# A change to a kernel

A Trainium2 kernel in raw Bass. Each change is traced through the code before it is run; then its result is given, and at the end why.

## The inputs

From the reference program:

~~~python
D_MODEL = 1024
BATCH = 1
SEQ = 256
DEPTH = 2
HEAD_DIM = 64
N_HEADS = D_MODEL // HEAD_DIM
D_MIX = N_HEADS * HEAD_DIM
H_A = N_HEADS // 2
H_B = N_HEADS - H_A
H_C = N_HEADS // 2
H_D = N_HEADS - H_C
D_FF = 256 * ((8 * D_MODEL + 3 * 256 - 1) // (3 * 256))
FFN_RES_WEIGHT = 0.5
Q_BLOCK = 128
MOBA_BLOCK = 256
MOBA_TOPK = 3
MOBA_Q_BLOCK = 64
DILATED_BRANCHES = ((128, 1), (512, 4), (2048, 16))
ROPE_THETA = 10000.0
RMS_EPS = 1e-6
N_EVEN = (DEPTH + 1) // 2
N_ODD = DEPTH // 2
DEPTH_2 = 1
NORM_EPS = 1e-6
PLE_DIM = 256
RW_HEADS = 8
RW_HEAD_DIM = 64
RW_WIDTH = RW_HEADS * RW_HEAD_DIM
RW_DECAY_LORA = 64
RW_ICLR_LORA = 64
RW_GATE_LORA = 128
RW_GN_EPS = 64e-5
RW_COLS = 3 * RW_WIDTH + 2 * RW_DECAY_LORA + 2 * RW_ICLR_LORA + RW_GATE_LORA
MLA_HEADS = 8
MLA_NOPE_DIM = 64
MLA_ROPE_DIM = 32
MLA_V_DIM = 64
MLA_QK_DIM = MLA_NOPE_DIM + MLA_ROPE_DIM
MLA_Q_RANK = 256
MLA_KV_RANK = 128
MLA_COLS = MLA_Q_RANK + MLA_KV_RANK + MLA_ROPE_DIM
N_BRANCHES = 2
def setup_inputs(seed=0):
    out = dict(first_inputs(seed))
    for name, value in second_inputs(seed + 1).items():
        if name != "x":
            out[name + "_2"] = value
    return out
def setup_inputs(seed=0):
    import zlib
    import numpy as np
    out = dict(_drawn_inputs(seed))
    spreads = {}
    factors = {'norm_ffn1': 2.891,
     'g_q_b': 7.936,
     'g_k_b': 8.0,
     'b_f': 3.716,
     'g_q_c': 6.557,
     'g_k_c': 6.888,
     'g_q_d': 8.0,
     'g_k_d': 8.0,
     'norm_ffn2': 3.442,
     'rw_w2_2': 64.0,
     'rw_a0_2': 3.967,
     'rw_k_k_2': 28.072,
     'rw_k_a_2': 8.646,
     'rw_gn_w_2': 26.584,
     'rw_gn_b_2': 64.0,
     'mla_g_qa_2': 8.0,
     'mla_g_kva_2': 5.497,
     'g_ple_2': 63.96,
     'rw_r_k_2': 5.367,
     'g_ffn_2': 8.0,
     'peer_u_2': 2.873}
    for name, (base, spread) in spreads.items():
        noise = np.random.default_rng([zlib.crc32(name.encode()), seed]).standard_normal(out[name].shape)
        drawn = base * np.exp(spread * noise) if base else spread * noise
        out[name] = __import__('jax').numpy.asarray(drawn.astype(out[name].dtype))
    for name, factor in factors.items():
        out[name] = (out[name] * factor).astype(out[name].dtype)
    return out
~~~

## The kernel

This version passes the check below. Parts that the changes do not touch are left out, as marked.

~~~python
from contextlib import ExitStack
import concourse.bass as bass
import numpy as np
from concourse import mybir
F32 = mybir.dt.float32
U32 = mybir.dt.uint32
F32R = mybir.dt.float32r
I32 = mybir.dt.int32
ACT = mybir.ActivationFunctionType
ALU = mybir.AluOpType
AX = mybir.AxisListType
P = 128
T = 256
D = 1024
KC = D // P
HD = 64
# ... lines 17 to 108 left out
def build(nc, A, out):
    ctx = ExitStack()
    with ctx:
        sb = lambda name, shape, dt=F32: ctx.enter_context(nc.sbuf_tensor(name + "_sb", shape, dt))
        sem = lambda name: ctx.enter_context(nc.semaphore(name))
        xT = sb("xT", [P, KC, T])
        xn_at = nc.sbuf_base
        xn = sb("xn", [P, KC, T])
        sq_at = nc.sbuf_base
# ... lines 118 to 121 left out
        vec = sb("vec", [P, NVEC])
        rstd = sb("rstd", [P, T])
        std = sb("std", [P, T])
        sgate = sb("sgate", [P, 2, T])
        hT = sb("hT", [P, 2, T])
        small = sb("small", [P, 256])
        ARENA = 28416
        arena_at = nc.sbuf_base
        arena = sb("arena", [P, ARENA])
        bank = [ctx.enter_context(nc.psum_tensor(f"bank{b}", [P, 512], F32)) for b in range(8)]
        def view(at, *shape, dt=None):
            n = int(np.prod(shape))
            assert at + n <= ARENA
            v = arena[:, at : at + n]
            if dt is not None:
                v = v.bitcast(dt)
            names = "abcde"[: len(shape)]
            if len(shape) == 1:
                return v
            return v.rearrange(f"p ({' '.join(names)}) -> p {' '.join(names)}", **{n_: s for n_, s in zip(names[1:], shape[1:])})
        C = lambda name, w, off=0: con[:, CON[name] + off : CON[name] + off + w]
        V = lambda name, c=0: vec[:, VEC[name] + c : VEC[name] + c + 1]
        ident = C("ident", P)
        eps = lambda j: C("eps", 1, j)
        loaded_x, loaded_c, loaded_v = sem("loaded_x"), sem("loaded_c"), sem("loaded_v")
        slot_loaded = [sem(f"slot{i}_loaded") for i in range(RING)]
        slot_free = sem("slot_free")
        sq_ready, xn_ready = sem("sq_ready"), sem("xn_ready")
        x_ready, y_ready = sem("x_ready"), sem("y_ready")
        gu_ready, silu_ready, h_ready = sem("gu_ready"), sem("silu_ready"), sem("h_ready")
        scaled = sem("scaled")
        full = [sem(f"bank{b}_full") for b in range(8)]
        free = [sem(f"bank{b}_free") for b in range(8)]
        dve_done, act_done, pool_done = sem("dve_done"), sem("act_done"), sem("pool_done")
        named = {}
        def S(name):
            if name not in named:
                named[name] = sem(name)
            return named[name]
        SCALE = {0: 0.125, 1: 0.125, 2: 96.0 ** -0.5}
# ... lines 162 to 169 stand in the diff
        whi = lambda f, kind, g: parts[:, PAIR[kind, half_of(f, g)] :][:, 0:2048]
        wlo = lambda f, kind, g: parts[:, PAIR[kind, half_of(f, g)] + 2048 :][:, 0:2048]
        HH = fast("h_high", [P, 2, T], arena_at + 4 * 20480)
        HL = fast("h_low", [P, 2, T], arena_at + 4 * 20992)
        FFN_SLOTS = 3 * GROUPS
        QKV_SLOTS = 12
        IN2_SLOTS = 9
        IN2_FIRST = 4
        IN2_ORDER = (8, 7, 6, 2, 3, 0, 1, 4, 5)
        SPLIT0, _split = {}, 0
        for _phase, _count in ((("ffn", 0), FFN_SLOTS), (("qkv", 0), QKV_SLOTS), (("ffn", 1), FFN_SLOTS),
                               (("ffn", 2), FFN_SLOTS), (("qkv", 1), QKV_SLOTS), (("ffn", 3), FFN_SLOTS),
                               (("in2", 0), IN2_FIRST), (("in2", 1), IN2_SLOTS - IN2_FIRST)):
            SPLIT0[_phase] = _split
# ... lines 184 to 189 stand in the diff
        def splits_after(c):
            g = c // 2
            if c == 0:
                return [("up", 1)]
            return [("down", g)] if c % 2 == 0 else [("gate", g + 2), ("up", g + 2)] if g + 2 < GROUPS else []
        def place(kind, g):
            if (kind, g) in (("down", 0), ("up", 1)):
                return 3 if kind == "down" else 4
            if kind == "down":
                return 3 * g + 4 if g < GROUPS - 1 else FFN_SLOTS - 1
            return (max(3 * g - 1, 0)) + (kind == "up")
        fill_of, fills = {}, [0] * 8
        def plan(label, b):
            fills[b] += 1
            assert label not in fill_of, label
            fill_of[label] = (b, fills[b])
        def fill_begin(pe, label):
            b, n = fill_of[label]
            if n > 1:
                pe.wait_ge(free[b], n - 1)
            return bank[b]
        def fill_end(ins, label):
            ins.then_inc(full[fill_of[label][0]], 1)
        def take(eng, label):
            b, n = fill_of[label]
            eng.wait_ge(full[b], n)
            return bank[b]
        def give(ins, label):
            ins.then_inc(free[fill_of[label][0]], 1)
        def filled(eng, label):
            b, n = fill_of[label]
            eng.wait_ge(full[b], n)
        def emptied(eng, label):
            b, n = fill_of[label]
            eng.wait_ge(free[b], n)
        class Chain:
            def __init__(self, s):
                self.s, self.n = s, 0
            def link(self, eng, ins):
                ins.then_inc(self.s, 1)
# ... lines 230 to 270 left out
        QK = view(0, 16, T)
        VT = view(4096, 2, 16, HD + 1)
# ... lines 273 to 275 left out
        RCOL = small[:, 160:162]
# ... lines 277 to 289 left out
        WFH, WFL = fast("wf_high", [P, KC, 8], arena_at + 4 * 21568), fast("wf_low", [P, KC, 8], arena_at + 4 * 21632)
# ... lines 291 to 300 left out
        def chunks_of(l, s):
            if s < 4:
                return [("v", l, 2 * s), ("v", l, 2 * s + 1)]
            return [("qk", l, QK_STEPS[s - 4]), ("qk", l, QK_STEPS[s - 4] + 1)]
# ... lines 305 to 311 left out
        def plan_layer(l):
            plan(("rcol", l), 3)
            for s in range(QKV_SLOTS):
                for j, label in enumerate(chunks_of(l, s)):
                    plan(label, 4 + (2 * s + j) % 3)
# ... lines 317 to 399 left out
        HALF = [slice(0, HD), slice(HD, P)]
# ... lines 401 to 442 left out
        assert CON["heads"] + 3 * D <= CON["inv"]
# ... lines 444 to 450 left out
        LATE = {0: ("query", 12), 1: ("query", 13), 2: ("query", 14), 3: ("query", 15), 4: ("ple", 0), 5: ("ple", 4)}
# ... lines 452 to 506 left out
        for w in range(4):
# ... lines 508 to 512 left out
            for l in range(7):
# ... lines 514 to 520 left out
                else:
                    for u in range(4):
                        plan(("X", w, u), u)
# ... lines 524 to 610 left out
            def in2(i):
                k, n0 = in2_slot(i), 256 * IN2_ORDER[i]
                fetch(k, slot(k, KC, 256), rows(w2)[:, :, n0 : n0 + 256])
            for i in range(IN2_FIRST):
                in2(i)
            k = at["mla"]
            fetch(k, slot(k, 2, 768), rows(A["mla_w_qup_2"][0]))
            fetch(k + 1, slot(k + 1, 1, 1024), rows(A["mla_w_kvup_2"][0]))
            for i in range(IN2_FIRST, IN2_SLOTS):
                in2(i)
            def gate_weights(s):
                k = at["gates", s]
                fetch(k, slot(k, KC, 256), rows(w2)[:, :, 2336 + 256 * s : 2592 + 256 * s])
            def branch_weights(s):
                k, w = at["br", s], (A["w_br_mla_2"][0], A["w_br_rwkv_2"][0])[s // 2]
                fetch(k, slot(k, 4, 512), rows(w)[:, :, s % 2 * 512 : (s % 2 + 1) * 512])
            for s in range(7):
                gate_weights(s)
            branch_weights(0)
            gate_weights(7)
            for s in range(1, 4):
                branch_weights(s)
            square(at["wo", 2], A["w_out_2"][0], 4)
            square(at["wq"], A["peer_w_q_2"][0], 8)
            k = at["pp"]
            fetch(k, slot(k, 2, 1024), rows(A["w_ple_proj_2"][0]))
            square(at["pg"], A["w_ple_gate_2"][0], 4)
            for tb in range(2):
                for m in range(4):
                    sp.wait_ge(S("tail_xn"), KC * tail_step(9, tb) + 2 * m + 2)
                    sp.dma_start(rows(out)[:, 2 * m : 2 * m + 2, tokens_of(tb)], xn[:, 2 * m : 2 * m + 2, tokens_of(tb)])\
                      .then_inc(S("stored"), 16)
            sp.wait_ge(S("stored"), 8 * 16)
        @block.tensor
        def _(pe):
            owed = [0]
            owed_pairs = [0]
            def mm(dst, lhsT, rhs, start, stop_, loose=False):
                return pe.matmul(dst, lhsT, rhs, start=start, stop=stop_, skip_group_check=loose)
            def mm3(dst, w_hi, w_lo, x_hi, x_lo, start, stop_, loose=False):
# ... lines 651 to 656 stand in the diff
                    if n[0]:
                        ins.then_inc(who, n[0])
                        n[0] = 0
            def have(k, i=0):
                pe.wait_ge(slot_loaded[k % RING], 16 * (k // RING + 1) + 16 * i)
            def norm(n):
                dst = fill_begin(pe, ("ssq", n))
                for k in range(KC):
                    if k % 2 == 0:
                        pe.wait_ge(sq_ready, 4 * n + k // 2 + 1)
                    ins = mm(dst[:, 0:T], C("ones", P), (SQX[n] if n <= 5 else sq)[:, k, :], k == 0, k == KC - 1)
                    if k == 0:
                        release(ins)
                fill_end(ins, ("ssq", n))
            def ffn(f, n):
                base, base_s = CHUNKS * f, SPLIT0["ffn", f]
                def gate_up(c, i):
                    b, s, g = bank[4 + c % 2], c % 2, c // 2
                    if c >= 2:
                        pe.wait_ge(scaled, base + c - 1 + 4 * i)
                    for j, kind in enumerate(("gate", "up")):
                        if s == 0:
                            pe.wait_ge(split_ready, base_s + place(kind, g) + 1 + 6 * i)
                        hi = whi(f, kind, g).rearrange("p (k n) -> p k n", k=KC)
                        lo = wlo(f, kind, g).rearrange("p (k n) -> p k n", k=KC)
                        cols = slice(s * P, (s + 1) * P)
                        for kk in range(KC):
                            if c == 0 and j == 0:
                                pe.wait_ge(xn_ready, KC * n + kk + 1)
                            first, ins = mm3(b[:, j * T : (j + 1) * T], hi[:, kk, cols], lo[:, kk, cols],
                                             xh[:, kk, :], xl[:, kk, :], kk == 0, kk == KC - 1)
                            if c == 0 and j + kk == 0:
                                release(first)
                        if s == 1 and j == 0:
                            ins.then_inc(pair_used, 1)
                    ins.then_inc(gu_ready, 1)
                    if c == 0:
                        norm(n)
                    if s == 1:
                        owed_pairs[0] += 1
                def down(c, i):
# ... lines 698 to 703 left out
                    for m in range(KC):
                        cols = slice(m * P, (m + 1) * P)
                        first, ins = mm3(bank[m // 2][:, (m % 2) * T : (m % 2 + 1) * T], hi[:, cols], lo[:, cols],
                                         HH[:, c % 2, :], HL[:, c % 2, :], c == 0 and m % 2 == 0, c == CHUNKS - 1, loose=True)
                        if m == 0:
                            release(first)
# ... lines 710 to 728 left out
            OUT_EARLY = {0: ((0,), (4, 1), (5, 2)), 1: ((4, 5), (6, 7), (0, 1)), 2: ()}
# ... lines 730 to 736 left out
            def out_early(l, i):
                for kk in OUT_EARLY[l][i]:
                    out_ready(l, kk)
                    for m in range(4, 8):
                        k = at["wo", l] + m // 2
                        first = kk == OUT_EARLY[l][0][0]
                        if first and m % 2 == 0:
# ... lines 744 to 746 left out
                        ins = mm(b[:, (m % 2) * T : (m % 2 + 1) * T], slot(k, KC, 256)[:, kk, (m % 2) * P : (m % 2 + 1) * P],
                                 MIX[:, kk, :], first and m % 2 == 0, False, loose=True)
                        if first and m == 4:
# ... lines 750 to 782 left out
            def q_of(l, h):
                return QM[0:96, h, :] if l == 2 else head(QK, 0, h)
            def k_of(l, h):
                return KM[0:96, h, :] if l == 2 else head(QK, 8, h)
# ... lines 787 to 814 left out
            def soft_values(l, i):
                b = fill_begin(pe, ("ov", l, i))
                for e in range(2):
# ... lines 818 to 824 left out
                    v = (VM if l == 2 else VT)
# ... lines 826 to 862 left out
            def stick_scores(p):
                b = [fill_begin(pe, ("z", 0, p, e)) for e in range(2)]
                for e in range(2):
                    ins = mm(b[e][:, 0:T], head(QK, 8, 2 * p + e)[:, 0:P], head(QK, 0, 2 * p + e), True, False, loose=True)
                for e in range(2):
                    q, k = head(QK, 0, 2 * p + e), head(QK, 8, 2 * p + e)
# ... lines 869 to 876 left out
            def stick_values(p):
                b = fill_begin(pe, ("o", 0, p))
                for e in range(2):
                    pe.wait_ge(S("stick_ready"), 2 * (2 * p + e + 1))
                for half in range(2):
                    for e in range(2):
                        h = 2 * p + e
                        o, w = b[e * HD : (e + 1) * HD, 0:T], ZW[2 * (p % 2) + e]
                        if half == 0:
                            ins = mm(o, VT[:, 0, h, 0:HD], w[:, 0:T], True, False)
                        else:
                            ins = mm(o[:, P:T], VT[:, 1, h, 0:HD], w[:, T : T + P], False, True)
                fill_end(ins, ("o", 0, p))
            def stick_and_soft():
                for t in range(4 + 3):
                    if t < 4:
                        soft_scores(0, t)
                        stick_scores(t)
                    if 1 <= t <= 4:
                        soft_turned(0, t - 1)
                        stick_sums(t - 1)
                    if 2 <= t < 6:
                        stick_values(t - 2)
                        soft_values(0, t - 2)
                    if t >= 4:
                        out_early(0, t - 4)
                    if t >= 3:
                        soft_mixed(0, t - 3)
            def layer(l):
                if l == 0:
                    pe.wait_ge(S("masks_loaded"), 16)
                first = 4 * l
                for s in range(QKV_SLOTS):
                    pe.wait_ge(split_ready, SPLIT0["qkv", l] + s + 1)
                    w_hi = qhi(s).rearrange("p (k n) -> p k n", k=KC)
                    w_lo = qlo(s).rearrange("p (k n) -> p k n", k=KC)
                    for half, label in enumerate(chunks_of(l, s)):
                        b = fill_begin(pe, label)
                        cols = slice(half * P, (half + 1) * P)
                        for kk in range(KC):
# ... lines 917 to 927 stand in the diff
                        if l == 1 and (s, half) in ((10, 1), (11, 0)):
                            pe.wait_ge(S("rope_ready"), 7)
                            soft_scores(1, s - 10)
                        if s == 0 and half == 1:
                            norm(1 + 3 * l)
                        if s == 1 and half == 0:
                            b = fill_begin(pe, ("rcol", l))
                            pe.wait_ge(S("rstd_ready"), 2 + 3 * l)
                            for tb in range(2):
                                ins = mm(b[:, tb : tb + 1], rstd[0:1, tb * P : (tb + 1) * P], C("ones", 1)[0:1, :], True, True)
                            fill_end(ins, ("rcol", l))
                    owed_pairs[0] += 1
                    for i in norms_at(l, s):
                        head_norm(l, i)
                    for i in turns_at(s):
                        m = qk_pairs[l][i][0]
                        b = fill_begin(pe, ("rot", l, i))
                        pe.wait_ge(S("hn_ready"), first + i + 1)
                        fill_end(mm(b[:, 0:512], C("turn", P), QK[:, m : m + 2, :].rearrange("p a b -> p (a b)"), True, True),
                                 ("rot", l, i))
                    if l == 1 and s == 8:
                        b = fill_begin(pe, ("forget", 1))
                        pe.wait_ge(S("wf_split"), 1)
                        for kk in range(KC):
                            ins = mm3(b[0:8, 0:T], WFH[:, kk, :], WFL[:, kk, :], xh[:, kk, :], xl[:, kk, :], kk == 0, kk == KC - 1)[1]
                        fill_end(ins, ("forget", 1))
# ... lines 954 to 965 stand in the diff
                    soft(1, 8)
                    out_product(l, MIX, PAIRS[1])
            def second_in():
                def rope_key():
                    have(at["rope"])
                    w = slot(at["rope"], KC, 32)
                    b = fill_begin(pe, ("u", 18))
                    for kk in range(KC):
                        pe.wait_ge(xn_ready, KC * 6 + kk + 1)
                        ins = mm(b[64:96, 0:T], w[:, kk, :], xn[:, kk, :], kk == 0, kk == KC - 1)
                        if kk == 0:
                            release(ins)
                    fill_end(ins, ("u", 18))
                    owed[0] += 1
                def chunks(i):
                    pe.wait_ge(split_ready, SPLIT0["in2", 0] + i + 1)
                    w = [part.rearrange("p (k n) -> p k n", k=KC) for part in (in2_hi(i), in2_lo(i))]
                    for half in range(2):
                        m = 2 * IN2_ORDER[i] + half
                        cols = slice(half * P, (half + 1) * P)
                        b = fill_begin(pe, ("u", m))
                        for kk in range(KC):
                            if i + half == 0:
                                pe.wait_ge(S("x2_ready"), kk + 1)
                            first, ins = mm3(b[:, 0:T], w[0][:, kk, cols], w[1][:, kk, cols], x2h[:, kk, :], xl[:, kk, :],
                                             kk == 0, kk == KC - 1)
                            if kk == 0:
                                release(first)
                        fill_end(ins, ("u", m))
                    owed_pairs[0] += 1
                rope_key()
                for i in range(3):
                    chunks(i)
                latent_squares()
                chunks(3)
                queries_keys()
                chunks(4)
                turns()
                for i in range(5, 8):
                    chunks(i)
# ... lines 1006 to 1020 left out
            def gates(first, last):
                for m in range(first, last):
# ... lines 1023 to 1062 left out
            def lora():
# ... lines 1064 to 1066 left out
                for j, name in enumerate(("lw", "la")):
                    for pair in range(2):
                        b = [fill_begin(pe, (name, d, pair)) for d in range(2)]
                        for half in range(2):
                            cols = slice((2 * pair + half) * P, (2 * pair + half + 1) * P)
                            for d in range(2):
                                ps = slice(64 * d, 64 * d + 64)
                                ins = mm(b[d][:, half * T : (half + 1) * T], LORA[j][ps, cols], US[ps, 12 + j, :], True, True)
# ... lines 1075 to 1118 left out
            def recurrence():
# ... lines 1120 to 1136 left out
                for w, (d, c) in enumerate(WAVES):
# ... lines 1138 to 1149 left out
                    for l in range(7):
                        for u in range(4):
# ... lines 1152 to 1156 left out
                            for e in range(2):
                                cols = HALF[e]
                                if l == 6:
                                    ins = mm(b[late, cols], M4[u][early, e, 0, late], TNTT[u][early, 0, e, :], True, True)
                                    continue
                                for ps in HALF:
                                    if l:
                                        ins = mm(b[ps, cols], LV[u][l % 2][ps, e, :], TNTT[u][ps, 0, e, :], True, True)
                                    else:
                                        ins = mm(b[ps, cols], LV[u][0][ps, e, :], ident[ps, ps], True, True)
                            fill_end(ins, ("W", w, l, u))
                        if l == 0:
# ... lines 1169 to 1173 left out
                            for u in range(4):
                                j = 4 * d + u
                                b = fill_begin(pe, ("X", w, u))
# ... lines 1177 to 1182 left out
                                fill_end(ins, ("X", w, u))
# ... lines 1184 to 1203 left out
                    for u in range(4):
                        b = fill_begin(pe, ("U", w, u))
                        emptied(pe, ("X", w, u))
                        emptied(pe, ("TT", w, 6, u))
                        for e in range(2):
                            cols = HALF[e]
                            mm(b[early, cols], TNTT[u][early, 1, e, :], XX[u][early, cols], True, True)
                            ins = mm(b[late, cols], TO[u][:, e, :], XX[u][:, cols], True, True)
# ... lines 1212 to 1223 left out
                    if w < 2:
                        for u in range(4):
                            emptied(pe, ("bkt", 4 * d + u))
                            b = fill_begin(pe, ("ST", w, u))
                            for e in range(2):
                                ps = slice(64 * e, 64 * e + 64)
                                cols = slice(u * P + e * HD, u * P + (e + 1) * HD)
                                mm(b[ps, 0:HD], BKTM[:, 4 * d + u, 0, HALF[e]], UU[u][:, e * HD : (e + 1) * HD], True, False)
                                ins = mm(b[ps, 0:HD], BKTM[:, 4 * d + u, 1, HALF[e]], VTM[:, c, cols], False, True)
# ... lines 1233 to 1253 left out
            def experts():
# ... lines 1255 to 1287 left out
                def projection(first):
                    k = at["pp"]
                    if first == 0:
                        have(k)
                        pe.wait_ge(S("p_loaded"), 16)
                    for m in range(first, first + 4):
                        b = fill_begin(pe, ("pp", m))
                        for kk in range(2):
                            ins = mm(b[:, 0:T], slot(k, 2, 1024)[:, kk, m * P : (m + 1) * P], PIN[:, kk, :], kk == 0, kk == 1)
                            if m + kk == first:
                                release(ins)
                        fill_end(ins, ("pp", m))
                    owed[0] += first == 4
# ... lines 1301 to 1379 left out
        def _(act):
# ... lines 1381 to 1406 left out
            def norm(n):
# ... lines 1408 to 1413 left out
                if n <= 5:
                    name, c0 = norm_g[n]
                    for m in range(4):
                        residual_done(act, n, [m])
                        for k in (2 * m, 2 * m + 1):
                            act.activation(xh[:, k, :], xT[:, k, :], ACT.Copy, scale=V(name, c0 + k)).then_inc(xh_ready, 1)
# ... lines 1420 to 1427 left out
            def root(n):
# ... lines 1429 to 1433 left out
                act.activation(rstd[:, :], std[:, :], ACT.Exp, scale=-0.5).then_inc(S("rstd_ready"), 1)
# ... lines 1435 to 1499 left out
                for e in range(2):
                    act.wait_ge(S("z_ready"), 2 * p + e + 1)
                    act.activation(zl[e], bank[fill_of["z", 0, p, e][0]][:, 0:384], ACT.Abs).then_inc(S("abs_ready"), 1)
                for e in range(2):
                    act.wait_ge(S("abs_ready"), 2 * p + e + 1)
                    act.activation(zl[e], zl[e], ACT.Exp, scale=-0.125).then_inc(S("zexp_ready"), 1)
                for e in range(2):
                    act.wait_ge(S("zexp_ready"), 2 * p + e + 1)
                    act.activation(zl[e], zl[e], ACT.Ln, bias=C("one", 1)).then_inc(S("ln_ready"), 1)
            def stick_weights(p):
                for e in range(2):
                    b = take(act, ("z", 0, p, e))
                    give(act.activation(ZW[2 * (p % 2) + e], b[:, 0:384], ACT.Exp, scale=0.125), ("z", 0, p, e))
            def layer(l):
                if l == 0:
                    act.wait_ge(S("masks_loaded"), 16)
                act.preload_act_table_set("natural_log_exp_and_others")
                high_qkv(l, 1)
                root(1 + 3 * l)
                high_qkv(l, 2)
                if l == 1:
                    act.wait_ge(S("wf_loaded"), 16)
                    act.activation(WFH[:, :, :], WF, ACT.Copy).then_inc(S("wf_high"), 1)
                first, n = 4 * l, len(qk_pairs[l])
                def roots(i):
                    b = take(act, ("hssq", l, i))
                    if i >= 2:
                        act.wait_ge(S("hn_ready"), first + i - 1)
                    give(act.activation(HSTD[i % 2], b[:, 0:512], ACT.Ln, bias=eps(0), scale=1.0 / HD), ("hssq", l, i))
                    emptied(act, ("hssq", l, i))
                    act.activation(HSTD[i % 2], HSTD[i % 2], ACT.Exp, scale=-0.5).then_inc(S("hrstd_ready"), 1)
                for s in range(QKV_SLOTS):
                    if s + 3 < QKV_SLOTS:
                        high_qkv(l, s + 3)
                    if l == 1 and s == 10:
                        emptied(act, ("forget", 1))
                        act.wait_ge(S("bf_loaded"), 16)
                        chain.link(act, act.activation(FG[0:8, 0, :], FG[0:8, 2, :], ACT.Abs, bias=small[0:8, 40:41]))
                        chain.link(act, act.activation(FG[0:8, 0, :], FG[0:8, 0, :], ACT.Exp, scale=-1.0))
                        act.activation(FG[0:8, 0, :], FG[0:8, 0, :], ACT.Ln, bias=C("one", 1)[0:8, :]).then_inc(S("fln_ready"), 1)
# ... lines 1540 to 1547 stand in the diff
                                       ACT.Square).then_inc(S("hsq_ready"), 1)
                    if l == 1 and s == 10:
                        soft_exp(1, 0)
                    if l == 1 and s == 11:
                        soft_out(1, 0)
                    if 0 <= s - 5 < n:
                        roots(s - 5)
                if l == 1:
                    soft(1, 8, {2: lambda: roots(7)})
                else:
                    for t in range(4 + 1):
                        if t < 4:
                            stick_keep(t)
                        if t >= 1:
                            stick_weights(t - 1)
                        if t < 4:
                            soft_exp(0, t)
                        if t >= 1:
                            soft_out(0, t - 1)
            def second_in():
                for k in range(KC):
                    act.wait_ge(xn_ready, KC * 6 + k + 1)
                    act.activation(x2h[:, k, :], xn[:, k, :], ACT.Copy).then_inc(S("x2h_ready"), 1)
                high_in2(1)
                act.dma_start(LORA[0], A["rw_w2_2"][0].rearrange("d l n -> (d l) n")).then_inc(S("lora_loaded"), 16)
                act.dma_start(LORA[1], A["rw_a2_2"][0].rearrange("d l n -> (d l) n")).then_inc(S("lora_loaded"), 16)
                act.dma_start(LORA[2], A["rw_g2_2"][0]).then_inc(S("lora_loaded"), 16)
                b = take(act, ("u", 18))
                give(act.activation(KR[64:96, :], b[64:96, 0:T], ACT.Copy), ("u", 18))
                def chunks(i):
                    for half in range(2):
                        m = 2 * IN2_ORDER[i] + half
                        b = take(act, ("u", m))[:, 0:T]
                        if m >= 15:
                            give(act.activation(CKV if m == 17 else CQ[:, m - 15, :], b, ACT.Copy), ("u", m))
                            continue
                        if 8 <= m < 12:
                            act.wait_ge(S("shifted"), 1)
                        act.activation(US[:, m, :], b, ACT.Copy, scale=REST_MU[:, m : m + 1])
                        give(act.activation(U0[:, U0_AT(m), 1 : T + 1], b, ACT.Copy, scale=HALF_MU[:, m : m + 1]), ("u", m))
# ... lines 1588 to 1623 left out
                for name, to in (("lw", None), ("la", RATE)):
                    for pair in range(2):
                        for d in range(2):
                            b = take(act, (name, d, pair))
                            for half in range(2):
                                j, cols = 4 * d + 2 * pair + half, b[:, half * T : (half + 1) * T]
                                if name == "lw":
                                    ins = act.activation(CF[:, j, :, :], cols.rearrange("p (c t) -> p c t", c=2), ACT.Sigmoid,
                                                         bias=V("rw_w0_2", j))
                                else:
                                    ins = act.activation(RATE[:, j, :], cols, ACT.Sigmoid, bias=V("rw_a0_2", j))
# ... lines 1635 to 1667 left out
            def recurrence():
# ... lines 1669 to 1685 left out
                for w, (d, c) in enumerate(WAVES):
# ... lines 1687 to 1692 left out
                    for u in range(4):
                        b = take(act, ("X", w, u))
                        give(act.activation(XX[u], b[:, 0:P], ACT.Copy), ("X", w, u))
# ... lines 1696 to 1731 left out
            def experts():
# ... lines 1733 to 1754 left out
                def root_of(n, tb):
# ... lines 1756 to 1759 left out
                    act.activation(rstd[:, tokens_of(tb)], std[:, tokens_of(tb)], ACT.Exp, scale=-0.5).then_inc(S("tail_rstd"), 1)
# ... lines 1761 to 1771 left out
                for u, (tb, h) in enumerate(UNITS):
# ... lines 1773 to 1801 left out
                    if u in LATE:
                        kind, first = LATE[u]
                        if kind == "query":
                            query_out(first)
                        else:
                            for m in range(first, first + 4):
# ... lines 1808 to 1828 left out
        def _(dve):
# ... lines 1830 to 1842 left out
            def norm(n):
# ... lines 1844 to 1847 left out
                for k in range(KC):
                    dve.scalar_tensor_tensor(out=xn[:, k, :], in0=xT[:, k, :], scalar=V(name, c0 + k), in1=rstd[:, :],
# ... lines 1850 to 1854 left out
            def low_x(n, m):
                name, c0 = norm_g[n]
                for k in (2 * m, 2 * m + 1):
                    dve.wait_ge(xh_ready, KC * n + k + 1)
                    dve.scalar_tensor_tensor(out=xl[:, k, :], in0=xT[:, k, :], scalar=V(name, c0 + k), in1=xh[:, k, :],
                                             op0=ALU.mult, op1=ALU.subtract).then_inc(xn_ready, 1)
            def ffn(f, n):
# ... lines 1862 to 1870 left out
                def chunk(c, i=0):
# ... lines 1872 to 1875 left out
                    dve.tensor_tensor(GU[c % 2][:, :, :], bank[4 + c % 2][:, :].rearrange("p (a b) -> p a b", a=2),
                                      rstd[:, :].unsqueeze(1).broadcast_to([P, 2, T]), ALU.mult).then_inc(scaled, 1)
# ... lines 1878 to 1904 left out
            def residual(label, n=None):
                for m in range(4):
                    b = take(dve, (*label, m))
                    xs = xT[:, 2 * m : 2 * m + 2, :].rearrange("p a b -> p (a b)")
                    give(dve.tensor_tensor(xs, xs, b[:, :], ALU.add), (*label, m))
# ... lines 1910 to 1913 left out
            def soft_max(l, i):
                for e in range(2):
                    j = (2 * i + e) % 6
                    b = take(dve, ("s", l, i, e))
                    if l == 2:
                        link(dve.tensor_reduce(MX[:, 2 * j : 2 * j + 2], b[:, 0:512].rearrange("p (a b) -> p a b", a=2), AX.X, ALU.max))
# ... lines 1920 to 1962 left out
            def layer(l):
                if l == 0:
                    dve.wait_ge(S("masks_loaded"), 16)
                low_qkv(l, 1)
                if l == 1:
                    dve.wait_ge(S("wf_high"), 1)
                    dve.tensor_tensor(WFL[:, :, :], WF, WFH[:, :, :], ALU.subtract).then_inc(S("wf_split"), 1)
                dve.wait_ge(S("rstd_ready"), 2 + 3 * l)
                b = take(dve, ("rcol", l))
                give(dve.tensor_copy(RCOL, b[:, 0:2]), ("rcol", l))
                emptied(dve, ("rcol", l))
                def normalise(i):
                    m, g, rope = qk_pairs[l][i]
                    dve.wait_ge(S("hrstd_ready"), 4 * l + i + 1)
                    qk = QK[:, m : m + 2, :].rearrange("p a b -> p (a b)")
                    dve.scalar_tensor_tensor(out=qk, in0=qk, scalar=V(g), in1=HSTD[i % 2], op0=ALU.mult,
                                             op1=ALU.mult).then_inc(S("hn_ready"), 1)
                def turn(i):
                    m = qk_pairs[l][i][0]
                    b = take(dve, ("rot", l, i))
                    qk = QK[:, m : m + 2, :]
                    table = lambda name: C(name, T).unsqueeze(1).broadcast_to([P, 2, T])
                    rot = ROT.rearrange("p (a b) -> p a b", a=2)
                    if 4 * l + i:
                        dve.wait_ge(S("rope_ready"), 4 * l + i)
                    give(dve.tensor_tensor(rot, b[:, 0:512].rearrange("p (a b) -> p a b", a=2), table("sin"), ALU.mult),
                         ("rot", l, i))
                    link(dve.tensor_tensor(qk, qk, table("cos"), ALU.mult))
                    emptied(dve, ("rot", l, i))
                    dve.tensor_tensor(qk, qk, rot, ALU.add).then_inc(S("rope_ready"), 1)
                def forget():
                    dve.wait_ge(S("bf_loaded"), 16)
                    dve.wait_ge(S("fln_ready"), 1)
                    link(dve.tensor_scalar(FG[0:8, 1, :], FG[0:8, 2, :], small[0:8, 40:41], 0.0, ALU.add, ALU.min))
                    link(dve.tensor_tensor(FG[0:8, 2, :], FG[0:8, 1, :], FG[0:8, 0, :], ALU.subtract))
                    link(dve.memset(FG[0:8, 1, :], 1.0))
                    link(dve.tensor_tensor_scan(FG[0:8, 3, :], FG[0:8, 1, :], FG[0:8, 2, :], 0.0, ALU.mult, ALU.add))
                    dve.tensor_scalar(FG[0:8, 0, :], FG[0:8, 3, :], 8.0, None, ALU.mult).then_inc(S("sums_ready"), 1)
                    dve.tensor_scalar(FG[0:8, 1, :], FG[0:8, 3, :], -8.0, None, ALU.mult).then_inc(S("sums_ready"), 1)
                for s in range(QKV_SLOTS):
                    if l == 1 and s == 9:
                        b = take(dve, ("forget", 1))
                        give(dve.tensor_tensor(FG[0:8, 2, :], b[0:8, 0:T], rstd[0:8, :], ALU.mult), ("forget", 1))
# ... lines 2006 to 2020 stand in the diff
                                    forget()
                    if s == 0:
                        low_qkv(l, 2)
                    if s + 3 < QKV_SLOTS:
                        low_qkv(l, s + 3)
                    for i in norms_at(l, s):
                        normalise(i)
                    for i in turns_at(s):
                        turn(i)
                if l == 1:
                    soft(1, 8, {2: lambda: normalise(6), 3: lambda: normalise(7)})
                else:
                    for t in range(4 + 4):
                        if t < 4:
                            soft_max(0, t)
                            stick_relu(t)
                            stick_sum(t)
                        if 2 <= t < 6:
                            soft_norm(0, t - 2)
                            stick_out(t - 2)
                        if 3 <= t < 7:
                            soft_mixed(0, t - 3)
                low(2 * l + 1, "gate", 0)
                low(2 * l + 1, "up", 0)
                residual(("y", l), 3 * l + 2)
            def second_in():
                r = slice(64, 96)
                dve.tensor_scalar(HALF_MU, vec[:, VEC["rw_mu_2"] : VEC["rw_mu_2"] + 15], 0.5, None, ALU.mult)
                dve.tensor_scalar(REST_MU, vec[:, VEC["rw_mu_2"] : VEC["rw_mu_2"] + 15], -1.0, 1.0, ALU.mult, ALU.add)\
                   .then_inc(S("mu_ready"), 1)
                for k in range(KC):
                    dve.wait_ge(S("x2h_ready"), k + 1)
                    dve.tensor_tensor(xl[:, k, :], xn[:, k, :], x2h[:, k, :], ALU.subtract).then_inc(S("x2_ready"), 1)
                low_in2(1)
                link(dve.memset(U0[:, :, 0:1], 0.0))
                link(dve.memset(U0[:, :, T + 1 : T + 2], 0.0))
                dve.wait_ge(S("pos_loaded"), 16)
                link(dve.tensor_copy(POSF[r, :], POS[r, :]))
                link(dve.tensor_scalar(POSF[r, :], POSF[r, :], C("inv", 1)[r, :], None, ALU.mult))
                whole, hi, lo = 12582912.0, 6.28125, 0.0019353071795864769
# ... lines 2061 to 2130 left out
            def latent():
# ... lines 2132 to 2144 left out
                def first():
# ... lines 2146 to 2148 left out
                soft(2, 4, {3: first, 4: lambda: shift(0, 4), 5: lambda: keys(0), 6: lambda: rate(0), 7: lambda: keys(1),
# ... lines 2150 to 2272 left out
            def best_sums(tb, heads):
# ... lines 2274 to 2294 left out
                for half in range(2):
                    ins = dve.tensor_reduce((E0, E1)[half], EQ[:, half, :, :], AX.X, ALU.add)
# ... lines 2297 to 2302 left out
            def experts():
# ... lines 2304 to 2322 left out
                def normed(n, tb):
                    name, c0 = norm_g[n]
                    dve.wait_ge(S("tail_rstd"), tail_step(n, tb) + 1)
                    for k in range(KC):
                        dve.scalar_tensor_tensor(out=xn[:, k, tokens_of(tb)], in0=xT[:, k, tokens_of(tb)], scalar=V(name, c0 + k),
                                                 in1=rstd[:, tokens_of(tb)], op0=ALU.mult, op1=ALU.mult).then_inc(S("tail_xn"), 1)
# ... lines 2329 to 2381 left out
                for half in range(2):
                    cols = slice(512 * half, 512 * half + 512)
                    dve.tensor_tensor(ACC[1][:, cols], VSUM[:, cols], bank[2 + half][:, :], ALU.add).then_inc(S("sums_out"), 1)
# ... lines 2385 to 2500 left out
~~~

## The check

Each version is built for the chip and then run in the instruction-level simulator with its race detector on. The run must end, and the outputs must be finite and agree with the reference within bounds. A version can fail by a data race, a semaphore race, a deadlock, NaN or inf, wrong values, a read of memory that it has not written, or a refusal by the build. The simulator fills memory that was never written with NaN and refuses most reads of bytes that still belong to an earlier tile. The race detector takes semaphore waits and drains, with what follows from them, as order. Queue order serves between TensorE's matmuls and transposes, except in the row-tile case below; on another engine it does not order a compute instruction's write after an earlier compute instruction's read, whatever the distance. It also counts as data races, when nothing orders them, two engines on one PSUM bank and 32-partition quadrant, reads included; two matmuls from different row tiles of one tiling mode into one bank and quadrant; and two Pool instructions in which different Q7 cores both read or both write the same 16 partitions, the cores being counted from each operand's start partition. A wait on an engine's compute instruction covers its earlier compute instructions. Most reads of SBUF or PSUM bytes last written under another tensor's name are refused, padding included.

## Change 1, to the kernel above

~~~diff
--- before.py
+++ after.py
@@ -162,8 +162,9 @@
         fast = lambda name, shape, at_: nc.alloc_sbuf_tensor_at(name + "_sb", shape, F32R, offset=at_)
         hi_ready, split_ready, pair_used = sem("hi_ready"), sem("split_ready"), sem("pair_used")
         xh_ready, hraw_ready, hh_ready = sem("xh_ready"), sem("hraw_ready"), sem("hh_ready")
-        xh = fast("xh", [P, KC, T], xn_at)
-        xl = fast("xl", [P, KC, T], sq_at)
+        assert sq_at == xn_at + 4 * KC * T
+        xhl = fast("x_high_low", [P, 2, KC, T], xn_at)
+        xh, xl = xhl[:, 0, :, :], xhl[:, 1, :, :]
         PAIR = {("gate", 0): 8192, ("up", 0): 12288, ("gate", 1): 0, ("up", 1): 4096, ("down", 0): 16384, ("down", 1): 16384}
         parts = fast("parts", [P, 26112], arena_at)
         half_of = lambda f, g: (g + (f == 2)) % 2
@@ -184,6 +185,7 @@
             _split += _count
         qhi = lambda s: parts[:, (22016, 8192, 12288)[s % 3] :][:, 0:2048]
         qlo = lambda s: parts[:, (24064, 10240, 14336)[s % 3] :][:, 0:2048]
+        qhl = lambda s: parts[:, (22016, 8192, 12288)[s % 3] :][:, 0:4096].rearrange("p (a k n) -> p a k n", a=2, k=KC)
         x2h = parts[:, 15648:17696].rearrange("p (k n) -> p k n", k=KC)
         in2_hi = lambda s: parts[:, (17696, 21792)[s % 2] :][:, 0:2048]
         in2_lo = lambda s: parts[:, (19744, 23840)[s % 2] :][:, 0:2048]
@@ -651,6 +653,9 @@
                 first = mm(dst, w_hi, x_hi, start, False, loose)
                 mm(dst, w_lo, x_hi, False, False, loose)
                 return first, mm(dst, w_hi, x_lo, False, stop_, loose)
+            def mm_wide(b, fixed_hi, fixed_lo, moved, start, stop_):
+                first = mm(b[:, 0 : 2 * T].rearrange("p (a t) -> p a t", a=2), fixed_hi, moved, start, False, True)
+                return first, mm(b[:, 0:T], fixed_lo, moved[:, 0, :], False, stop_, True)
             def release(ins):
                 assert not (owed[0] and owed_pairs[0])
                 for n, who in ((owed, slot_free), (owed_pairs, pair_used)):
@@ -917,11 +922,9 @@
                             if s == 0 and half == 0:
                                 pe.wait_ge(xn_ready, KC * (1 + 3 * l) + kk + 1)
                             if s < 4:
-                                head_, ins = mm3(b[:, 0:T], xh[:, kk, cols], xl[:, kk, cols], w_hi[:, kk, :], w_lo[:, kk, :],
-                                                 kk == 0, kk == KC - 1)
+                                head_, ins = mm_wide(b, xh[:, kk, cols], xl[:, kk, cols], qhl(s)[:, :, kk, :], kk == 0, kk == KC - 1)
                             else:
-                                head_, ins = mm3(b[:, 0:T], w_hi[:, kk, cols], w_lo[:, kk, cols], xh[:, kk, :], xl[:, kk, :],
-                                                 kk == 0, kk == KC - 1)
+                                head_, ins = mm_wide(b, w_hi[:, kk, cols], w_lo[:, kk, cols], xhl[:, :, kk, :], kk == 0, kk == KC - 1)
                             if kk == 0:
                                 release(head_)
                         fill_end(ins, label)
@@ -954,12 +957,10 @@
                 if l == 1:
                     soft_turned(1, 0)
                     head_norm(1, 6)
-                for j in (5, 6, 7):
-                    emptied(pe, ("v", l, j))
+                pe.wait_ge(S("v_scaled"), 8 * (l + 1))
                 pe.wait_ge(S("rope_ready"), 4 * (l + 1))
                 if l == 0:
-                    for m in (9, 10, 11):
-                        emptied(pe, ("qk", l, m))
+                    pe.wait_ge(S("qk_scaled"), 16)
                     stick_and_soft()
                     out_product(l, MIX)
                 else:
@@ -1540,8 +1541,7 @@
                     if l == 1 and s == 11:
                         soft_exp(1, 1)
                     if 0 <= s - 4 < n:
-                        for label in chunks_of(l, s):
-                            emptied(act, label)
+                        act.wait_ge(S("qk_scaled"), 16 * l + 2 * (s - 3))
                         i = s - 4
                         m = qk_pairs[l][i][0]
                         act.activation(HSQ[i % 2], QK[:, m : m + 2, :].rearrange("p a b -> p (a b)"),
@@ -2006,15 +2006,18 @@
                     if s < 4:
                         for _, _, j in chunks_of(l, s):
                             b = take(dve, ("v", l, j))
-                            give(dve.tensor_scalar(VT[:, j % 2, 4 * (j // 2) : 4 * (j // 2) + 4, 0:HD],
-                                                   b[:, 0:T].rearrange("p (a c) -> p a c", a=4), RCOL[:, j % 2 : j % 2 + 1],
-                                                   None, ALU.mult), ("v", l, j))
+                            v = VT[:, j % 2, 4 * (j // 2) : 4 * (j // 2) + 4, 0:HD]
+                            give(dve.tensor_reduce(v, b[:, 0 : 2 * T].rearrange("p (h a c) -> p a c h", h=2, a=4), AX.X, ALU.add), ("v", l, j))
+                            emptied(dve, ("v", l, j))
+                            dve.tensor_scalar(v, v, RCOL[:, j % 2 : j % 2 + 1], None, ALU.mult).then_inc(S("v_scaled"), 1)
                             if j == 0:
                                 dve.memset(VT[:, :, :, HD:], 1.0).then_inc(S("ones_ready"), 1)
                     else:
                         for _, _, m in chunks_of(l, s):
                             b = take(dve, ("qk", l, m))
-                            give(dve.tensor_tensor(QK[:, m, :], b[:, 0:T], rstd[:, :], ALU.mult), ("qk", l, m))
+                            give(dve.tensor_reduce(QK[:, m, :], b[:, 0 : 2 * T].rearrange("p (a t) -> p t a", a=2), AX.X, ALU.add), ("qk", l, m))
+                            emptied(dve, ("qk", l, m))
+                            dve.tensor_tensor(QK[:, m, :], QK[:, m, :], rstd[:, :], ALU.mult).then_inc(S("qk_scaled"), 1)
                             if l == 1 and (s, m) in ((10, 9), (11, 10)):
                                 soft_max(1, s - 10)
                                 if s == 10:
~~~

### Trace

1. Inventory, in diff order.
 - `xhl` [P,2,KC,T] F32R at `xn_at` replaces separate `xh` and `xl`, with an assert on `sq_at`.
 - `qhl(s)` views 4096 columns of `parts` as [P,2,KC,256].
 - `mm_wide` issues a 512-column matmul, then a 256-column one, into one bank.
 - The QKV loop uses `mm_wide`, filling banks 4, 5 and 6 over columns 0:512.
 - PE's `emptied` waits on v and qk labels become `v_scaled` and `qk_scaled` waits.
 - ACT's square waits on `qk_scaled`.
 - DVE evacuates with `tensor_reduce`, waits on its own release, then scales in place and increments the new semaphores.

2. Does the merged tensor cover the same bytes? `xn` is 8*256*4 = 8192 bytes per partition and `sq_at` is taken directly after its allocation. The assert asks for `xn_at` + 4*8*256 = `xn_at` + 8192. These agree. `xhl[:, 0]` covers the old `xh` and `xhl[:, 1]` the old `xl`. In `second_in`, `xl` is written while `xn` is live, and both now lie inside `x_high_low`. The ownership rule is by bytes last written. `parts` already spans `QK = view(0, 16, T)` and is used at 22016 upward while `QK` is live under `arena`, so a partial write does not claim the whole tensor. `xn` bytes stay under `xn`.

3. Do the weight views line up? `qhi`/`qlo` starts are 22016/24064, 8192/10240 and 12288/14336, each 2048 apart. The last view ends at 22016+4096 = 26112, exactly the width of `parts`. With a=2, k=8, the remainder n is 256. `qhl(s)[:, :, kk, :]` is therefore high then low, [P,2,256]. Waiting for `split_ready >= SPLIT0["qkv", l] + s + 1` precedes both, as it preceded the old reads of both parts.

4. Arithmetic of `mm_wide`. For s < 4 the stationary operand is `xh[:, kk, cols]` (128 columns), moving [P,2,256]. Columns 0:256 get xh·whi and 256:512 get xh·wlo; the second matmul adds xl·whi to 0:256. Adding the halves gives the old three products. For s >= 4 the halves are whi·xh and whi·xl, plus wlo·xh: again the same three. `moved[:, 0, :]` is the high part in both cases.

5. PSUM flags and size. The output is 512 fp32 = 2048 bytes, one bank, and the moving operand is 512 columns, the limit that the Trainium skill's TensorE page gives for every dtype. At kk=0 `start` clears the bank's bits and the wide matmul overwrites all 512 columns. The narrow one adds at 0:256. At kk=1..7 both add. Only 0:256 receives a stop at kk=7. Could an unstopped upper half matter? The Trainium skill's PSUM page says `last_mm` has no observable effect. In the code, `stick_values` starts `o` over 0:T and stops only `o[:, P:T]`, so columns 0:P are also evacuated without a stop; the new matmuls additionally skip the group check.

6. Does the wide write touch a bank still in use? `plan(label, 4 + (2 * s + j) % 3)` gives each chunk a whole bank, and `fill_begin` waits for `free[b] >= n-1`. The reduce that increments `free` is the last PSUM reader; scaling touches only SBUF. A first fill has no `free` wait, but bank 4's first chunk waits `xn_ready` per kk; the preceding FFN readers are DVE instructions ahead of those increments. Bank ownership was never by half, so widening adds no new conflict.

7. Readiness of the merged moving operand. At s=0, half=0, kk, PE waits `xn_ready >= KC*(1+3*l)+kk+1`; `low_x` increments that after writing `xl[:, k, :]`, itself after `xh_ready`. By s=4, the first trip with `xhl` moving, all eight have been waited for. The wide read of both halves is covered.

8. Shapes of the reductions. V: `p (h a c) -> p a c h` with h=2, a=4, c=64 gives [P,4,64,2]; the output is [P,4,64], row step 65. QK: [P,256,2] into [P,256]. Each has one PSUM input, free axis X, fp32 output in SBUF, and the same argument form as the existing `tensor_reduce` in `soft_max`. The strided PSUM read costs time only. RCOL as a per-partition scalar is unchanged.

9. Is the in-place scale ordered after the reduce? Queue order on VectorE is not enough. The line `emptied(dve, ("v", l, j))` waits `free[b] >= n`, incremented by the reduce's completion; the QK form has the same wait. Could another increment satisfy it? Fill n+1 cannot begin before `free` reaches n, so only this reduce can supply it.

10. Counts of `v_scaled`. Four slots, two chunks each, give 8 per layer; PE waits 8, then 16. These waits precede the value products. The ones column lies at HD: and is disjoint from 0:HD. The removed waits on chunks 5, 6, 7 protected completion of V; the new count covers all eight.

11. Counts of `qk_scaled`. Slots 4..11 give 16 per layer. ACT at s=4 waits 16*l+2, at s=7 16*l+8, at s=11 16*l+16. DVE follows the same s order, so the two chunks squared are complete. In layer 0 ACT squares only the normalised pairs (`first = 4*l` implies four); PE's wait for 16 covers the stick heads. In layer 1 all eight pairs are squared, up to 32. `normalise` waits `hrstd_ready`, downstream of ACT's wait, hence after the scale.

12. Can earlier bank release expose later writes to scale operands? `rstd` is next rewritten by ACT after later norms. In layer 0 PE waits all 16 scales before its attention work that leads there; in layer 1 ACT itself waits for 32. RCOL's rewrite in layer 1 is behind a PE fill after the layer-0 `v_scaled` wait. Arena reuse of QK and VT follows PE's reads, which follow those waits.

13. Is there a cycle? DVE's self-wait depends only on an already issued reduce. ACT's wait at s needs chunks of s, whose high weights ACT issued in earlier trips through `high_qkv(l, s + 3)`. At (10,9), DVE enters `soft_max` after its scale; PE issues `soft_scores(1, 0)` without needing that scale. At the layer's end PE's waits have all their producers ahead. No cycle appears.

14. Remaining unknowns: other waits on qk/v labels could stand in omitted lines, and the semaphore total cannot be formed for the two new names. The riskiest new access is the in-place scale and its readers; `emptied(dve, ("qk", l, m))`, `qk_scaled` and `v_scaled` close it. The half without a stop is next, closed by step 5. The printed lines show no fault, so the forecast is a pass.

Verdict before the run: it passes the check (chance of passing: 85 in 100).

### Result

The version passed the check. It also gave the right result on a Trainium2 chip.

## Why change 1 passed

A near version read memory that it had not written, or went out of bounds:

~~~text
RuntimeError: Attempt to read data for sbuf tensor x_high_low_sb_51 (id: 20) accessed memory that's potentially conflicting with
  - xh_sb_49 (line 162, 
~~~

From that version to this one:

~~~diff
--- before.py
+++ after.py
@@ -163,7 +163,7 @@
         hi_ready, split_ready, pair_used = sem("hi_ready"), sem("split_ready"), sem("pair_used")
         xh_ready, hraw_ready, hh_ready = sem("xh_ready"), sem("hraw_ready"), sem("hh_ready")
-        xh = fast("xh", [P, KC, T], xn_at)
-        xl = fast("xl", [P, KC, T], sq_at)
+        assert sq_at == xn_at + 4 * KC * T
         xhl = fast("x_high_low", [P, 2, KC, T], xn_at)
+        xh, xl = xhl[:, 0, :, :], xhl[:, 1, :, :]
         PAIR = {("gate", 0): 8192, ("up", 0): 12288, ("gate", 1): 0, ("up", 1): 4096, ("down", 0): 16384, ("down", 1): 16384}
         parts = fast("parts", [P, 26112], arena_at)
~~~

The place most easily broken is the new moving operand `xhl[:, :, kk, :]`, read by `mm_wide` for every chunk with s >= 4. Its bytes are written elsewhere: ACT writes `xh[:, k, :]` and `low_x` on DVE writes `xl[:, k, :]`. The deciding rule is the check's own: most reads of bytes last written under another tensor's name are refused.

Here `xh, xl = xhl[:, 0, :, :], xhl[:, 1, :, :]` makes both writers slices of `x_high_low`, so writes and wide read share one name. The assert `sq_at == xn_at + 4 * KC * T` keeps the low half at its old address: 4*8*256 = 8192 bytes per partition.

The near version kept `xh` and `xl` as allocations of their own at `xn_at` and `sq_at`, and laid `xhl` over them as a third. Its message reports a read of `x_high_low_sb_51` conflicting with `xh_sb_49`, which names the pair directly: bytes written as `xh`, read as `x_high_low`. The lines that differ replace exactly those two allocations.

The weight operand `qhl(s)` was safe in both versions, since `qhi`, `qlo` and `qhl` are all views of `parts`. What the near version would do on a chip was not run.

The trace in hindsight. Step 2 bears on the outcome: it places `xhl[:, 0]` and `xhl[:, 1]` over the old bytes and notes that ownership goes by bytes last written. It does not say that the ACT and DVE writes now carry the name that the wide read uses, which is the point shown by the near run; step 14 ranks the in-place scale as riskiest instead. The counts hold: 8 `v_scaled` per layer, and `qk_scaled` waits from 16*l+2 to 16*l+16. The match of squared pair to chunk in step 11 rests on `QK_STEPS` and `qk_pairs`, which are left out. The pass, on the chip too, settles step 5's doubt about the half without a stop for this kernel.

To carry over. When one wide operand replaces two separately allocated tensors, check that the last write of those bytes before each read through the new tensor goes through a slice of it, because matching addresses alone do not satisfy a checker that tracks the name last written.
